# A change to a kernel

A Trainium2 kernel in Tile for eight cores. Each change is traced through the code before it is run; then its result is given, and at the end why.

## The inputs

From the reference program:

~~~python
D_MODEL = 1024
BATCH = 1
SEQ = 512
DEPTH = 1
DEC_BATCH = 1
DEC_SEQ = 1024
PAST_LEN = 128
GRID_W = 64
NA_HEADS = 8
NA_HEAD_DIM = D_MODEL // 16
NA_WIDTH = NA_HEADS * NA_HEAD_DIM
NA_KH_MAX = 8
NA_KW = 16
GLA_HEADS = 4
GLA_KEY_WIDTH = D_MODEL // 4
GLA_VAL_WIDTH = D_MODEL // 2
GLA_DK = GLA_KEY_WIDTH // GLA_HEADS
GLA_DV = GLA_VAL_WIDTH // GLA_HEADS
GLA_GATE_RANK = 16
GLA_GATE_NORMALIZER = 16.0
GLA_CHUNK = 16
D_FF = 4 * D_MODEL
RMS_EPS = 1e-6
IN_WIDTHS = (NA_WIDTH, NA_WIDTH, NA_WIDTH, GLA_KEY_WIDTH, GLA_KEY_WIDTH, GLA_VAL_WIDTH, GLA_VAL_WIDTH, GLA_GATE_RANK, GLA_GATE_RANK, D_MODEL, D_MODEL)
D_IN = sum(IN_WIDTHS)
kernel_name = 'hybrid_na_gla_encoder'
_first_inputs = setup_float32
_narrow_inputs = setup_float32
~~~

The reference program's inputs, by name, type and shape, before any split over the cores:

~~~text
x_prompt: bfloat16 [1, 512, 1024]
x_sample: bfloat16 [1, 1024, 1024]
norm_mix_g: bfloat16 [1, 1024]
w_in: bfloat16 [1, 1024, 5152]
b_in: bfloat16 [1, 5152]
na_rpb: bfloat16 [1, 8, 15, 31]
gk_fwd_w: bfloat16 [1, 16, 256]
gk_fwd_b: bfloat16 [1, 256]
gk_bwd_w: bfloat16 [1, 16, 256]
gk_bwd_b: bfloat16 [1, 256]
gla_norm_g: bfloat16 [1, 128]
w_br_na: bfloat16 [1, 512, 1024]
w_br_gla: bfloat16 [1, 512, 1024]
w_out: bfloat16 [1, 1024, 1024]
norm_mlp_g: bfloat16 [1, 1024]
w_up: bfloat16 [1, 1024, 4096]
w_down: bfloat16 [1, 4096, 1024]
norm_final_g: bfloat16 [1024]
~~~

## The kernel

This version passes the check below. Parts that the changes do not touch are left out, as marked.

~~~python
import concourse.bass as bass
import concourse.tile as tile
from concourse import mybir
from concourse.masks import make_identity
BF = mybir.dt.bfloat16
F32 = mybir.dt.float32
ACT = mybir.ActivationFunctionType
OP = mybir.AluOpType
AX = mybir.AxisListType
EPS = 1e-6
NEG = -1.0e30
ALL = ("core_a", "core_b", "hbm")
def input_shard_spec():
    return {
        "x_prompt": (None, ALL, None),
        "x_sample": (None, ALL, None),
        "na_rpb": (None, ALL, None, None),
        "gk_fwd_w": (None, None, ("core_a", "core_b")),
        "gk_bwd_w": (None, None, ("core_a", "core_b")),
        "gk_fwd_b": (None, ("core_a", "core_b")),
        "gk_bwd_b": (None, ("core_a", "core_b")),
    }
def kernel(tc, ins, outs):
    nc = tc.nc
    PE, DV, SC, GP, SY = nc.tensor, nc.vector, nc.scalar, nc.gpsimd, nc.sync
    groups = [list(range(8))]
    cst = tc.tile_pool(name="cst", bufs=1)
    wp = tc.tile_pool(name="wp", bufs=4)
    sb_cm = tc.tile_pool(name="sb", bufs=1)
    rot_cm = tc.tile_pool(name="rot", bufs=2)
    psp = tc.tile_pool(name="psp", bufs=1, space=bass.MemoryType.PSUM)
    dr = tc.tile_pool(name="dr", bufs=1, space=bass.MemoryType.DRAM)
    with cst as cst, wp as wp, psp as psp, dr as dr:
        sb = sb_cm.__enter__()
        rot = rot_cm.__enter__()
        def mmps():
            return psp.tile([128, 512], F32, name="mm", bufs=3)
        def tpps():
# ... lines 39 to 153 stand in the diff
            SC.activation(out=junk[:n], in_=x[:], func=ACT.Square, accum_out=ss[:n])
            ms = rot.tile([128, 1], F32, name="ms")
            DV.tensor_scalar(out=ms[:n], in0=ss[:n], scalar1=1.0 / 1024, scalar2=EPS, op0=OP.mult, op1=OP.add)
            rs = rot.tile([128, 1], F32, name="rs")
            GP.tensor_tensor(out=rs[:n], in0=ms[:n], in1=mhalf[:n], op=OP.pow)
            un = rot.tile([128, 1024], BF, name="ee", bufs=3)
            DV.tensor_scalar(out=un[:n], in0=x[:], scalar1=rs[:n], scalar2=None, op0=OP.mult)
            return un
# ... lines 162 to 174 stand in the diff
            for hf in range(2):
                ps = tpps()
                pv = ps[:].rearrange("p (k t) -> p k t", k=4)
                for k in range(4):
                    kk = hf * 4 + k
                    PE.transpose(pv[:, k, 64:192], ts[:, kk * 128:(kk + 1) * 128], idn[:])
                    PE.transpose(pv[:, k, 0:64], tp_[:64, kk * 128:(kk + 1) * 128], idn[:64, :64])
                evac(hf, pv)
        def ev_u(hf, pv):
            for k in range(4):
                kk = hf * 4 + k
                if k % 2 == 0:
                    DV.tensor_scalar(out=uT[:, kk, :], in0=pv[:, k, 0:192], scalar1=col[:, kk:kk + 1], scalar2=None, op0=OP.mult)
                else:
                    SC.activation(out=uT[:, kk, :], in_=pv[:, k, 0:192], func=ACT.Copy, scale=col[:, kk:kk + 1])
        def ev_x(hf, pv):
            SC.copy(out=xT[:, hf * 4:hf * 4 + 4, :], in_=pv[:, :, 0:192])
        tok_to_feat(uns, unp, ev_u)
        def proj(ps, lhs):
            for k in range(8):
                PE.matmul(ps, lhsT=lhs(k), rhs=uT[:, k, :], start=k == 0, stop=k == 7)
# ... lines 196 to 204 stand in the diff
        def half_evac(eng, out, pz, a, bcol, scale):
            ap = pz[a * 64:a * 64 + 64, 0:192]
            bc_ = col[a * 64:a * 64 + 64, bcol:bcol + 1]
            if len(out.shape) == 3:
                ap = ap.unsqueeze(1).to_broadcast([64, out.shape[1], 192])
            if eng is SC and scale == 1.0:
                SC.activation(out=out, in_=ap, func=ACT.Identity, bias=bc_)
            else:
                DV.tensor_scalar(out=out, in0=ap, scalar1=bc_, scalar2=scale, op0=OP.add, op1=OP.mult)
        for j in range(4):
            pz = mmps()
            proj(pz[:, 0:192], lambda k: uz[:, 0, k, j * 128:(j + 1) * 128])
            for a in range(2):
                g = 2 * (j % 2) + a
                pr = slice(0, 64) if j < 2 else slice(64, 128)
                half_evac(DV if j < 2 else SC, sA[pr, 2 * g:2 * g + 2, 0, :], pz, a, 20 + j, 0.125 if j < 2 else 1.0)
        for i in range(2):
            for j in range(4):
                pz = mmps()
# ... lines 224 to 234 stand in the diff
                proj(pz[:, 0:192], lambda k: uq[:, i, k, j * 128:(j + 1) * 128])
                for a in range(2):
# ... lines 237 to 244 stand in the diff
            proj(pz[:, 0:192], lambda k: uz[:, 1, k, g * 128:(g + 1) * 128])
            gg = rot.tile([128, 192], F32, name="gg")
            DV.tensor_scalar(out=gg[:], in0=pz[:, 0:192], scalar1=col[:, 28 + g:29 + g], scalar2=None, op0=OP.add)
# ... lines 248 to 254 stand in the diff
                    pz = mmps()
                    proj(pz[:, 0:192], lambda k: ug[i][:, j, k, f * 128:(f + 1) * 128])
# ... lines 257 to 397 stand in the diff
            for j in range(4):
                n = g * 4 + j
# ... lines 400 to 438 stand in the diff
            pv = ps[:].rearrange("p (n t) -> p n t", t=128)
# ... lines 440 to 447 stand in the diff
                ng = 2 if rk == 0 else 3
                nkey = ng * 128
                ks = slice(W0[w], W0[w] + 32)
                if rk == 0:
                    kvw, g0 = nkp[:, :, ks], 0
                else:
                    k0 = (rk - 1) * 4
# ... lines 455 to 461 stand in the diff
                sm = rot.tile([128, 1], F32, name="sm")
                SC.activation(out=P[:, 0:nkey], in_=sp[:, 0:nkey], func=ACT.Exp, bias=mx[:], accum_out=sm[:])
                rc = rot.tile([128, 1], F32, name="rc")
                DV.reciprocal(out=rc[:], in_=sm[:])
                DV.tensor_scalar(out=P[:, 0:nkey], in0=P[:, 0:nkey], scalar1=rc[:], scalar2=None, op0=OP.mult)
                pt = tpps()
                for j in range(ng):
                    PE.transpose(pt[:, j * 128:(j + 1) * 128], P[:, j * 128:(j + 1) * 128], idn[:])
                PT = rot.tile([128, 384], BF, name="PT")
                DV.tensor_copy(out=PT[:, 0:nkey], in_=pt[:, 0:nkey])
                po = atps()
                for j in range(ng):
                    PE.matmul(po[0:64, 0:128], lhsT=vn[:, w, g0 + j, :], rhs=PT[:, j * 128:(j + 1) * 128], start=j == 0, stop=j == ng - 1)
                if rk == 0:
                    SC.copy(out=sB[0:64, :, 16 * w:16 * w + 16], in_=po[0:64, 0:128].rearrange("p (r c) -> p r c", c=16))
                else:
                    s0 = (rk - 1) * 4
                    for par in range(2):
                        a = 64 + par * 64 + 16 * w
                        SC.copy(out=sB[0:64, s0:s0 + 4, a:a + 16],
                                in_=po[0:64, 0:128].rearrange("p (s two c) -> p s two c", two=2, c=16)[:, :, par, :])
        RB = sb.tile([128, 8, 192], BF, name="RB")
        with tc.collective(replica_groups=groups, shared_outs=[RB[:]], sems=1) as cc:
            (r0,) = cc.sems
            n1 = cc.remote_dma_broadcast_einops(RB[:], sB[:], remote_sem=r0, rearrange="R p S f -> S p R f")
            cc.wait_inc(r0, n1, acquire=[RB[:]])
        nao = cst.tile([128, 4, 192], BF, name="nao")
        glo = cst.tile([128, 4, 192], BF, name="glo")
        RBv = RB[:].rearrange("p (j two) t -> p j two t", two=2)
        for hf in range(2):
            DV.tensor_copy(out=glo[hf * 64:hf * 64 + 64], in_=RBv[64:128, :, hf, :])
            DV.tensor_copy(out=nao[hf * 64:hf * 64 + 64], in_=RBv[0:64, :, hf, :])
        rot_cm.__exit__(None, None, None)
        sb_cm.__exit__(None, None, None)
        sb_cm = tc.tile_pool(name="sb2", bufs=1, reuse_waits="tile")
        rot_cm = tc.tile_pool(name="rot2", bufs=2, reuse_waits="tile")
        sb = sb_cm.__enter__()
        rot = rot_cm.__enter__()
        cnt = [0]
        def wnext():
            cnt[0] += 1
            if cnt[0] <= 4:
                return sb.tile([128, 2, 8, 512], BF, name=f"w2_{cnt[0]}")
            return wunit()
        uup = []
# ... lines 507 to 520 stand in the diff
        rg = sb.tile([128, 4, 192], F32, name="rg")
        gln = sb.tile([128, 4, 192], BF, name="gln")
        for hf in range(2):
            ps = atps()
            PE.matmul(ps[:, 0:384], lhsT=ones[:], rhs=sqg[:, 2 * hf:2 * hf + 2, :], start=True, stop=True)
            rv = rg[:, 2 * hf:2 * hf + 2, :]
            SC.activation(out=rv, in_=ps[:, 0:384].rearrange("p (a t) -> p a t", a=2), func=ACT.Ln, scale=1.0 / 128, bias=epsc[:])
            SC.activation(out=rv, in_=rv, func=ACT.Exp, scale=-0.5)
        DV.scalar_tensor_tensor(out=gln[:], in0=glo[:], scalar=gn05[:], in1=rg[:], op0=OP.mult, op1=OP.mult)
        DV.tensor_tensor(out=gln[:], in0=gln[:], in1=sil[:], op=OP.mult)
        mg = sb.tile([128, 8, 192], BF, name="mg")
        ubv = [ubr[:, i].rearrange("p k c -> p (k c)").rearrange("p (k c) -> p k c", k=4) for i in range(2)]
        for f_ in range(8):
            ps = mmps()
            for i, src in enumerate((nao, gln)):
                for k in range(4):
                    PE.matmul(ps[:, i * 192:(i + 1) * 192], lhsT=ubv[i][:, k, f_ * 128:(f_ + 1) * 128], rhs=src[:, k, :], start=k == 0, stop=k == 3)
            mt = rot.tile([128, 2, 192], BF, name="mt")
            DV.scalar_tensor_tensor(out=mt[:], in0=tg[:, f_], scalar=1.0, in1=ps[:, 0:384].rearrange("p (a t) -> p a t", a=2), op0=OP.add, op1=OP.mult)
            DV.tensor_tensor(out=mg[:, f_, :], in0=mt[:, 0, :], in1=mt[:, 1, :], op=OP.add)
        h1 = sb.tile([128, 8, 192], F32, name="h1")
        psn = atps()
        for f_ in range(8):
            ps = mmps()
            for k in range(8):
                PE.matmul(ps[:, 0:192], lhsT=uo[:, f_ // 4, k, (f_ % 4) * 128:(f_ % 4 + 1) * 128], rhs=mg[:, k, :], start=k == 0, stop=k == 7)
            DV.scalar_tensor_tensor(out=h1[:, f_, :], in0=ps[:, 0:192], scalar=0.5, in1=xT[:, f_, :], op0=OP.mult, op1=OP.add)
            sq = rot.tile([128, 192], BF, name="sq")
            SC.activation(out=sq[:], in_=h1[:, f_, :], func=ACT.Square)
            PE.matmul(psn[:, 0:192], lhsT=ones[:], rhs=sq[:], start=f_ == 0, stop=f_ == 7)
        rn = sb.tile([128, 192], F32, name="rn")
        SC.activation(out=rn[:], in_=psn[:, 0:192], func=ACT.Ln, scale=1.0 / 1024, bias=epsc[:])
        SC.activation(out=rn[:], in_=rn[:], func=ACT.Exp, scale=-0.5)
        u2 = sb.tile([128, 8, 192], BF, name="u2")
        for f_ in range(8):
            DV.scalar_tensor_tensor(out=u2[:, f_, :], in0=h1[:, f_, :], scalar=col[:, 48 + f_:49 + f_], in1=rn[:], op0=OP.mult, op1=OP.mult)
        hd = sb.tile([128, 32, 192], BF, name="hd")
        for f_ in range(32):
            ps = mmps()
            u = uup[f_ // 8]
            for k in range(8):
                PE.matmul(ps[:, 0:192], lhsT=u[:, (f_ // 4) % 2, k, (f_ % 4) * 128:(f_ % 4 + 1) * 128], rhs=u2[:, k, :], start=k == 0, stop=k == 7)
            rl_ = rot.tile([128, 192], BF, name="rl_")
            SC.activation(out=rl_[:], in_=ps[:, 0:192], func=ACT.Relu)
            DV.tensor_tensor(out=hd[:, f_, :], in0=rl_[:], in1=rl_[:], op=OP.mult)
        pts, ptp = tpps(), tpps()
        pss, psq = atps(), atps()
        udv = [[u[:, j].rearrange("p k c -> p (k c)").rearrange("p (k c) -> p k c", k=4) for j in range(2)] for u in udn]
        for f_ in range(8):
            ps = mmps()
            for k in range(32):
                PE.matmul(ps[:, 0:192], lhsT=udv[k // 8][(k // 4) % 2][:, k % 4, f_ * 128:(f_ + 1) * 128], rhs=hd[:, k, :], start=k == 0, stop=k == 31)
            h2 = rot.tile([128, 192], F32, name="h2")
            DV.tensor_tensor(out=h2[:], in0=ps[:, 0:192], in1=h1[:, f_, :], op=OP.add)
            sq = rot.tile([128, 192], BF, name="sq")
            SC.activation(out=sq[:], in_=h2[:], func=ACT.Square)
            hg = rot.tile([128, 192], BF, name="hg")
            DV.tensor_scalar(out=hg[:], in0=h2[:], scalar1=col[:, 56 + f_:57 + f_], scalar2=None, op0=OP.mult)
            PE.matmul(pss[:, 0:1], lhsT=sq[:, 64:192], rhs=ones[:, 0:1], start=f_ == 0, stop=f_ == 7)
            PE.matmul(psq[0:64, 0:1], lhsT=sq[:, 0:64], rhs=ones[:, 0:1], start=f_ == 0, stop=f_ == 7)
            PE.transpose(pts[:, f_ * 128:(f_ + 1) * 128], hg[:, 64:192], idn[:])
            PE.transpose(ptp[0:64, f_ * 128:(f_ + 1) * 128], hg[:, 0:64], idn[:])
# ... lines 583 to 593 left out
        with tc.collective(replica_groups=groups, shared_outs=[Es[:], Ep[:]], sems=2) as cc:
            ra, rb = cc.sems
            n1 = cc.remote_dma_broadcast_einops(Es[:], Os[:], remote_sem=ra, repeat="R p f -> S p R f")
            n2 = cc.remote_dma_broadcast_einops(Ep[:], Op[:], remote_sem=rb, repeat="R p f -> S p R f")
            cc.wait_inc(ra, n1, acquire=[Es[:]])
            cc.wait_inc(rb, n2, acquire=[Ep[:]])
        for r in range(8):
            SY.dma_start(out=outs[1][0, r * 128:(r + 1) * 128, :], in_=Es[:, r, :])
        SY.dma_start(out=outs[0][0].rearrange("(r t) d -> t r d", t=64), in_=Ep[:])
        rot_cm.__exit__(None, None, None)
        sb_cm.__exit__(None, None, None)
~~~

## The check

Each version is built for the chip and then run in the instruction-level simulator with its race detector on. The run must end, and the outputs must be finite and agree with the reference within bounds. A version can fail by a data race, a semaphore race, a deadlock, NaN or inf, wrong values, a read of memory that it has not written, or a refusal by the build. The simulator fills memory that was never written with NaN and refuses most reads of bytes that still belong to an earlier tile. Tile gives a tile its slot at its first write; tiles of one tag take their slots in the order in which the code first writes them, while other ready work may be reordered; a deadlock over slots is found when the kernel is built.

## Change 1, to the kernel above

~~~diff
--- before.py
+++ after.py
@@ -39,115 +39,117 @@
             return psp.tile([128, 1024], BF, name="tp", bufs=2)
         def atps():
             return psp.tile([128, 512], F32, name="at", bufs=3)
+        idn = cst.tile([128, 128], BF, name="idn")
+        make_identity(nc, idn[:])
+        V = cst.tile([128, 128], BF, name="V")
+        GP.memset(V[64:96, :], 0.0)
         xs = cst.tile([128, 1024], BF, name="xs")
         xp = cst.tile([64, 1024], BF, name="xp")
         SY.dma_start(out=xs[:], in_=ins["x_sample"][0])
         SY.dma_start(out=xp[:], in_=ins["x_prompt"][0])
-        V = cst.tile([128, 128], BF, name="V")
-        GP.memset(V[:], 0.0)
         b = ins["b_in"]
-        def brow(r0, n, c0, src):
-            GP.dma_start(out=V[r0:r0 + n, c0:c0 + src.shape[1]], in_=src)
-        def b2(c0, n, w):
-            return b[0:1, c0:c0 + n * w].rearrange("o (n w) -> (o n) w", w=w)
+        gw = cst.tile([32, 128], BF, name="gw")
+        GP.memset(gw[:], 0.0)
+        def rows(t):
+            return t.rearrange("o (n w) -> (o n) w", w=128)
+        SC.dma_start(out=V[0:8, :], in_=rows(ins["norm_mix_g"][0:1, :]))
+        SC.dma_start(out=V[8:32, :], in_=rows(b[0:1, 0:3072]))
+        GP.dma_start(out=V[65:66, 0:32], in_=b[0:1, 3072:3104])
+        SY.dma_start(out=V[32:48, :], in_=rows(b[0:1, 3104:5152]))
+        SC.dma_start(out=V[48:56, :], in_=rows(ins["norm_mlp_g"][0:1, :]))
+        SY.dma_start(out=V[56:64, :], in_=ins["norm_final_g"].rearrange("(n w) -> n w", w=128))
+        GP.dma_start(out=V[64:65, :], in_=ins["gla_norm_g"][0:1, :])
+        GP.dma_start(out=V[66:67, 0:64], in_=ins["gk_fwd_b"][0:1, :])
+        GP.dma_start(out=V[66:67, 64:128], in_=ins["gk_bwd_b"][0:1, :])
+        GP.dma_start(out=gw[0:16, 0:64], in_=ins["gk_fwd_w"][0])
+        GP.dma_start(out=gw[16:32, 64:128], in_=ins["gk_bwd_w"][0])
+        hist = []
+        def wdma(out, in_):
+            d = SY.dma_start(out=out, in_=in_)
+            if len(hist) >= 3:
+                tc.add_manual_dep(d.ins, hist[-3].ins.name, mybir.DependencyInfo(mybir.DependencyClass.Sync, mybir.DependencyReason.DATA), reason="pace")
+            hist.append(d)
+        w_in = ins["w_in"][0]
+        def load8(u, src, c0):
+            for h_ in range(2):
+                wdma(u[:, 4 * h_:4 * h_ + 4, :], src[512 * h_:512 * h_ + 512, c0:c0 + 512].rearrange("(k p) c -> p k c", p=128))
+        def as4(u):
+            return u.rearrange("p k c -> p (k c)").rearrange("p (k c) -> p k c", k=4)
+        def load4(u, src):
+            for h_ in range(2):
+                wdma(as4(u)[:, 2 * h_:2 * h_ + 2, :], src[256 * h_:256 * h_ + 256, :].rearrange("(k p) c -> p k c", p=128))
         def wunit():
             return wp.tile([128, 2, 8, 512], BF, name="w")
-        w_in = ins["w_in"][0]
-        def wcols(src, c0):
-            return src[:, c0:c0 + 512].rearrange("(k p) c -> p k c", p=128)
         uz, uw, uq = wunit(), wunit(), wunit()
         ulr = cst.tile([128, 8, 32], BF, name="ulr")
-        SY.dma_start(out=uz[:, 0], in_=wcols(w_in, 1536))
-        SY.dma_start(out=ulr[:], in_=w_in[:, 3072:3104].rearrange("(k p) c -> p k c", p=128))
-        SY.dma_start(out=uw[:, 0], in_=wcols(w_in, 1024))
-        SY.dma_start(out=uw[:, 1], in_=wcols(w_in, 2048))
-        SY.dma_start(out=uq[:, 0], in_=wcols(w_in, 0))
-        SY.dma_start(out=uq[:, 1], in_=wcols(w_in, 512))
-        SY.dma_start(out=uz[:, 1], in_=wcols(w_in, 2560))
+        load8(uz[:, 0], w_in, 1536)
+        wdma(ulr[:], w_in[:, 3072:3104].rearrange("(k p) c -> p k c", p=128))
+        load8(uw[:, 1], w_in, 2048)
+        load8(uw[:, 0], w_in, 1024)
+        load8(uq[:, 0], w_in, 0)
+        load8(uq[:, 1], w_in, 512)
+        load8(uz[:, 1], w_in, 2560)
         ug = []
         for i in range(2):
             u = wunit()
-            SY.dma_start(out=u[:, 0], in_=wcols(w_in, 3104 + 512 * i))
-            SY.dma_start(out=u[:, 1], in_=wcols(w_in, 4128 + 512 * i))
+            load8(u[:, 0], w_in, 3104 + 512 * i)
+            load8(u[:, 1], w_in, 4128 + 512 * i)
             ug.append(u)
         ubr = wunit()
         for i, n in enumerate(("w_br_na", "w_br_gla")):
-            SY.dma_start(out=ubr[:, i].rearrange("p k c -> p (k c)").rearrange("p (k c) -> p k c", k=4),
-                         in_=ins[n][0].rearrange("(k p) c -> p k c", p=128))
+            load4(ubr[:, i], ins[n][0])
         uo = wunit()
         for i in range(2):
-            SY.dma_start(out=uo[:, i], in_=wcols(ins["w_out"][0], 512 * i))
-        brow(0, 8, 0, ins["norm_mix_g"][0:1, :].rearrange("o (n w) -> (o n) w", w=128))
-        brow(8, 24, 0, b2(0, 24, 128))
-        brow(32, 16, 0, b2(3104, 16, 128))
-        brow(48, 8, 0, ins["norm_mlp_g"][0:1, :].rearrange("o (n w) -> (o n) w", w=128))
-        brow(56, 8, 0, ins["norm_final_g"].rearrange("(n w) -> n w", w=128))
-        brow(64, 1, 0, ins["gla_norm_g"][0:1, :])
-        brow(65, 1, 0, b[0:1, 3072:3104])
-        brow(66, 1, 0, ins["gk_fwd_b"][0:1, :])
-        brow(66, 1, 64, ins["gk_bwd_b"][0:1, :])
-        gw = cst.tile([32, 128], BF, name="gw")
-        GP.memset(gw[:], 0.0)
-        GP.dma_start(out=gw[0:16, 0:64], in_=ins["gk_fwd_w"][0])
-        GP.dma_start(out=gw[16:32, 64:128], in_=ins["gk_bwd_w"][0])
-        idn = cst.tile([128, 128], BF, name="idn")
-        make_identity(nc, idn[:])
+            load8(uo[:, i], ins["w_out"][0], 512 * i)
         ones = cst.tile([128, 128], BF, name="ones")
         GP.memset(ones[:], 1.0)
         mhalf = cst.tile([128, 1], F32, name="mhalf")
         GP.memset(mhalf[:], -0.5)
         epsc = cst.tile([128, 1], F32, name="epsc")
         GP.memset(epsc[:], EPS)
-        sg16 = cst.tile([128, 1], F32, name="sg16")
-        GP.memset(sg16[0:64, :], 1.0 / 16)
-        GP.memset(sg16[64:128, :], -1.0 / 16)
-        mexc = cst.tile([128, 1], F32, name="mexc")
-        GP.memset(mexc[0:64, :], 0.0)
-        GP.memset(mexc[64:128, :], -1.0)
-        qsc = cst.tile([128, 1], F32, name="qsc")
-        GP.memset(qsc[0:64, :], 0.125)
-        GP.memset(qsc[64:128, :], 1.0)
-        onesT = sb.tile([128, 1024], BF, name="onesT", tag="st")
-        GP.memset(onesT[:], 1.0)
+        rl = 1440
+        T1 = dr.tile([16, rl], BF, name="T1")
+        ngt = rot.tile([16, rl], BF, name="ee", bufs=3)
+        GP.memset(ngt[:], NEG)
+        GP.dma_start(out=T1[:], in_=ngt[:])
+        t1 = T1[:]
+        rps = ins["na_rpb"][0, 0]
+        def t1_put(c0, n, bk, off, cstep, idx, sstep):
+            GP.dma_start(out=bass.AP(t1.tensor, t1.offset + c0 * rl + bk * 480 + off, [[32, 15], [rl + cstep, n], [1, 16]]),
+                         in_=bass.AP(rps.tensor, rps.offset + idx, [[31, 15], [sstep, n], [1, 16]]))
+        t1_put(0, 8, 0, 0, 0, 15, -1)
+        t1_put(8, 8, 0, 0, 1, 7, 0)
+        t1_put(0, 16, 1, 0, 1, 7, 0)
+        t1_put(0, 8, 2, 8, 1, 7, 0)
+        t1_put(8, 8, 2, 16, 0, 7, -1)
+        bia = [cst.tile([128, 3, 256 if i == 0 else 384], BF, name=f"bia{i}") for i in range(3)]
+        GP.memset(bia[1][:], NEG)
+        GP.memset(bia[2][:], NEG)
+        def bias_row(rk, p, off, dr):
+            GP.dma_start(out=bia[rk][p * 16:(p + 1) * 16, :, off:off + 256],
+                         in_=bass.AP(t1.tensor, t1.offset + dr * 32, [[rl, 16], [480, 3], [1, 256]]))
+        for r in range(8):
+            bias_row(0, r, 0, 7 - r)
+        for r in range(16):
+            dr, rs = (7 - r, 0) if r < 5 else ((3, r - 4) if r < 13 else (15 - r, 8))
+            bias_row(1 + r // 8, r % 8, (rs - 4 * (r // 8)) * 32, dr)
+        rmask = cst.tile([128, 12, 128], BF, name="rmask")
+        GP.memset(rmask[:], 1.0)
+        GP.memset(rmask[:, :, 0:1], 0.0)
         trif = cst.tile([128, 128], BF, name="trif")
         trib = cst.tile([128, 128], BF, name="trib")
         GP.affine_select(out=trif[:], in_=ones[:], pattern=[[1, 128]], compare_op=OP.is_ge, fill=0.0, base=0, channel_multiplier=-1)
         GP.affine_select(out=trib[:], in_=ones[:], pattern=[[-1, 128]], compare_op=OP.is_ge, fill=0.0, base=0, channel_multiplier=1)
-        T1 = dr.tile([16, 3 * 15 * 32], BF, name="T1")
-        ngt = rot.tile([16, 1440], BF, name="ee", bufs=3)
-        GP.memset(ngt[:], NEG)
-        GP.dma_start(out=T1[:], in_=ngt[:])
-        rl = 1440
-        t1 = T1[:]
-        rp = ins["na_rpb"]
-        rps = rp[0, 0]
-        def d_ap(c0, n, bk, off, cstep):
-            return bass.AP(t1.tensor, t1.offset + c0 * rl + bk * 480 + off, [[rl + cstep, n], [32, 15], [1, 16]])
-        def s_ap(idx, n, cstep):
-            return bass.AP(rps.tensor, rps.offset + idx, [[cstep, n], [31, 15], [1, 16]])
-        for c in range(8):
-            GP.dma_start(out=d_ap(c, 1, 0, 0, 0), in_=s_ap(15 - c, 1, 0))
-        GP.dma_start(out=d_ap(8, 8, 0, 0, 1), in_=s_ap(7, 8, 0))
-        GP.dma_start(out=d_ap(0, 16, 1, 0, 1), in_=s_ap(7, 16, 0))
-        GP.dma_start(out=d_ap(0, 8, 2, 8, 1), in_=s_ap(7, 8, 0))
-        for c in range(8, 16):
-            GP.dma_start(out=d_ap(c, 1, 2, 16, 0), in_=s_ap(15 - c, 1, 0))
-        bia = [cst.tile([128, 3, 256 if i == 0 else 384], BF, name=f"bia{i}") for i in range(3)]
-        GP.memset(bia[1][:], NEG)
-        GP.memset(bia[2][:], NEG)
-        def bsrc(dr0, n, rstep):
-            return bass.AP(t1.tensor, t1.offset + dr0 * 32, [[rstep * 32, n], [rl, 16], [480, 3], [1, 256]])
-        def bias_rows(rk, p0, n, off, dr0, rstep):
-            for r in range(n):
-                GP.dma_start(out=bia[rk][(p0 + r) * 16:(p0 + r + 1) * 16, :, off:off + 256],
-                             in_=bass.AP(t1.tensor, t1.offset + (dr0 + rstep * r) * 32, [[rl, 16], [480, 3], [1, 256]]))
-        bias_rows(0, 0, 8, 0, 7, -1)
-        bias_rows(1, 0, 5, 0, 7, -1)
-        for r in range(5, 8):
-            bias_rows(1, r, 1, (r - 4) * 32, 3, 0)
-        for r in range(8, 13):
-            bias_rows(2, r - 8, 1, (r - 8) * 32, 3, 0)
-        bias_rows(2, 5, 3, 128, 2, -1)
+        P1z = sb.tile([128, 12, 128], BF, name="P1z")
+        P2z = sb.tile([128, 12, 128], BF, name="P2z")
+        D1z = sb.tile([128, 12, 2, 128], BF, name="D1z")
+        D2z = sb.tile([128, 12, 2, 128], BF, name="D2z")
+        St = sb.tile([128, 12, 64], F32, name="St")
+        GP.memset(P1z[:, :, 0:64], 0.0)
+        GP.memset(P2z[:, :, 64:128], 0.0)
+        for t in (D1z, D2z):
+            GP.memset(t[:, :, 0, 64:128], 0.0)
+            GP.memset(t[:, :, 1, 0:64], 0.0)
         def norm_tok(x, n):
             junk = rot.tile([128, 1024], BF, name="ee", bufs=3)
             ss = rot.tile([128, 1], F32, name="ss")
@@ -162,13 +164,15 @@
         uns = norm_tok(xs, 128)
         unp = norm_tok(xp, 64)
         vps = tpps()
-        PE.transpose(vps[:, 0:128], V[:], idn[:])
-        col = cst.tile([128, 128], F32, name="col")
-        DV.tensor_copy(out=col[:], in_=vps[:, 0:128])
+        PE.transpose(vps[:, 0:96], V[0:96, :], idn[0:96, 0:96])
+        col = cst.tile([128, 96], F32, name="col")
+        DV.tensor_copy(out=col[:], in_=vps[:, 0:96])
         hb = cst.tile([128, 16], F32, name="hb")
         DV.tensor_scalar(out=hb[:], in0=col[:, 32:48], scalar1=0.5, scalar2=None, op0=OP.mult)
         gn05 = cst.tile([128, 1], F32, name="gn05")
         DV.tensor_scalar(out=gn05[:], in0=col[:, 64:65], scalar1=0.5, scalar2=None, op0=OP.mult)
+        ngkb = cst.tile([128, 1], F32, name="ngkb")
+        DV.tensor_scalar(out=ngkb[:], in0=col[:, 66:67], scalar1=-1.0, scalar2=None, op0=OP.mult)
         uT = cst.tile([128, 8, 192], BF, name="uT")
         xT = cst.tile([128, 8, 192], BF, name="xT")
         def tok_to_feat(ts, tp_, evac):
@@ -196,9 +200,9 @@
         sA = sb.tile([128, 8, 2, 192], BF, name="sA", tag="a6")
         sQ = sb.tile([128, 8, 192], BF, name="sQ", tag="sq")
         sL = sb.tile([32, 192], BF, name="sL")
-        RA = sb.tile([128, 8, 2, 192], BF, name="RA", tag="ra")
-        RQ = sb.tile([128, 8, 192], BF, name="RQ")
-        RL = sb.tile([32, 8, 192], BF, name="RL", tag="rl")
+        RA = sb.tile([128, 2, 1536], BF, name="RA")
+        RQ = sb.tile([128, 1536], BF, name="RQ")
+        RL = sb.tile([32, 1536], BF, name="RL", tag="rl")
         pz = mmps()
         proj(pz[0:32, 0:192], lambda k: ulr[:, k, :])
         DV.tensor_scalar(out=sL[:], in0=pz[0:32, 0:192], scalar1=col[0:32, 65:66], scalar2=None, op0=OP.add)
@@ -224,11 +228,15 @@
                 proj(pz[:, 0:192], lambda k: uw[:, i, k, j * 128:(j + 1) * 128])
                 for a in range(2):
                     half_evac((DV, SC)[a], sA[i * 64:i * 64 + 64, 2 * j + a, 1, :], pz, a, (16, 24)[i] + j, 1.0)
+        SEGS = ((0, 64, 0, 512), (64, 192, 512, 1536))
         with tc.collective(replica_groups=groups, shared_outs=[RL[:], RA[:]], sems=1) as cc:
             (r0,) = cc.sems
-            n1 = cc.remote_dma_broadcast_einops(RL[:], sL[:], remote_sem=r0, repeat="R p f -> S p R f")
-            n2 = cc.remote_dma_broadcast_einops(RA[:].rearrange("p r a f -> p r (a f)"), sA[:].rearrange("p r a f -> p r (a f)"), remote_sem=r0, rearrange="R p S f -> S p R f")
-            cc.wait_inc(r0, n1 + n2, acquire=[RL[:], RA[:]])
+            n_ = 0
+            for a0, a1, b0, b1 in SEGS:
+                n_ += cc.remote_dma_broadcast_einops(RL[:, b0:b1].rearrange("p (r t) -> p r t", r=8), sL[:, a0:a1], remote_sem=r0, repeat="R p t -> S p R t")
+            for a0, a1, b0, b1 in SEGS:
+                n_ += cc.remote_dma_broadcast_einops(RA[:, :, b0:b1].rearrange("p a (r t) -> p a r t", r=8), sA[:, :, :, a0:a1], remote_sem=r0, rearrange="R p S a t -> S p a R t")
+            cc.wait_inc(r0, n_, acquire=[RL[:], RA[:]])
         for i in range(2):
             for j in range(4):
                 pz = mmps()
@@ -237,8 +245,10 @@
                     half_evac((DV, SC)[i], sQ[i * 64:i * 64 + 64, 2 * j + a, :], pz, a, 8 + 4 * i + j, (0.125, 1.0)[i])
         with tc.collective(replica_groups=groups, shared_outs=[RQ[:]], sems=1) as cc:
             (r0,) = cc.sems
-            n1 = cc.remote_dma_broadcast_einops(RQ[:], sQ[:], remote_sem=r0, rearrange="R p S f -> S p R f")
-            cc.wait_inc(r0, n1, acquire=[RQ[:]])
+            n_ = 0
+            for a0, a1, b0, b1 in SEGS:
+                n_ += cc.remote_dma_broadcast_einops(RQ[:, b0:b1].rearrange("p (r t) -> p r t", r=8), sQ[:, :, a0:a1], remote_sem=r0, rearrange="R p S t -> S p R t")
+            cc.wait_inc(r0, n_, acquire=[RQ[:]])
         sil = cst.tile([128, 4, 192], BF, name="sil")
         for g in range(4):
             pz = mmps()
@@ -248,7 +258,7 @@
             tt = rot.tile([128, 192], F32, name="tt")
             SC.activation(out=tt[:], in_=gg[:], func=ACT.Tanh, scale=0.5)
             DV.scalar_tensor_tensor(out=sil[:, g, :], in0=tt[:], scalar=1.0, in1=gg[:], op0=OP.add, op1=OP.mult)
-        tg = cst.tile([128, 8, 2, 192], F32, name="tg")
+        tg = cst.tile([128, 8, 2, 192], BF, name="tg")
         for i in range(2):
             for j in range(2):
                 for f in range(4):
@@ -257,141 +267,91 @@
                     ff = i * 4 + f
                     SC.activation(out=tg[:, ff, j, :], in_=pz[:, 0:192], func=ACT.Tanh, scale=0.5, bias=hb[:, j * 8 + ff:j * 8 + ff + 1])
         tok_to_feat(xs, xp, ev_x)
-        def seq_copy(eng, dst, src):
-            eng.tensor_copy(out=dst[:, 0:512].rearrange("p (r t) -> p r t", r=8), in_=src[:, :, 0:64])
-            eng.tensor_copy(out=dst[:, 512:1536].rearrange("p (r t) -> p r t", r=8), in_=src[:, :, 64:192])
-        qd = sb.tile([128, 1536], BF, name="qd")
-        kd = sb.tile([128, 1536], BF, name="kd")
-        vv = sb.tile([128, 1536], BF, name="vv")
-        nqB = sb.tile([64, 12, 128], BF, name="nqB")
-        vW = sb.tile([128, 4, 24 * 32], BF, name="vW", tag="a6")
-        nk = sb.tile([64, 1536], BF, name="nk")
-        seq_copy(DV, qd[0:64], RA[0:64, :, 0, :])
-        seq_copy(DV, qd[64:128], RA[0:64, :, 0, :])
-        seq_copy(DV, kd[0:64], RA[64:128, :, 0, :])
-        seq_copy(DV, kd[64:128], RA[64:128, :, 0, :])
-        seq_copy(DV, vv[:], RA[:, :, 1, :])
-        zl = rot.tile([128, 1536], F32, name="fd", bufs=4)
-        zm = rot.tile([128, 1536], F32, name="fd", bufs=4)
-        for j, (src, n) in enumerate(((RL[:, :, 0:64], 512), (RL[:, 0:4, 64:192], 512), (RL[:, 4:8, 64:192], 512))):
+        QK1, vv = RA[:, 0], RA[:, 1]
+        QK2 = sb.tile([128, 1536], BF, name="QK2")
+        def ftile():
+            return rot.tile([128, 1536], F32, name="fd", bufs=4)
+        def etile():
+            return rot.tile([128, 1536], BF, name="ee", bufs=3)
+        def v12(t):
+            return t[:].rearrange("p (n t) -> p n t", t=128)
+        def v24(t):
+            return t[:].rearrange("p (n t) -> p n t", t=64)
+        def bc(t, n):
+            return t[:].unsqueeze(2).to_broadcast([128, t.shape[1], n])
+        sp_ = ftile()
+        for j in range(3):
             pz = atps()
-            PE.matmul(pz[:, :], lhsT=gw[:], rhs=src, start=True, stop=True)
             sl = slice(j * 512, (j + 1) * 512)
-            SC.activation(out=zl[:, sl], in_=pz[:], func=ACT.Abs, bias=col[:, 66:67])
-            DV.tensor_scalar(out=zm[:, sl], in0=pz[:], scalar1=col[:, 66:67], scalar2=0.0, op0=OP.add, op1=OP.min)
-        SC.activation(out=zl[:], in_=zl[:], func=ACT.Exp, scale=-1.0)
-        SC.activation(out=zl[:], in_=zl[:], func=ACT.Ln, bias=1.0)
-        DV.tensor_tensor(out=zm[:], in0=zm[:], in1=zl[:], op=OP.subtract)
-        scn = rot.tile([128, 1536], F32, name="fd", bufs=4)
-        DV.tensor_tensor_scan(out=scn[:, 0:512], data0=onesT[:, 0:512], data1=zm[:, 0:512], initial=0.0, op0=OP.mult, op1=OP.add)
-        DV.tensor_tensor_scan(out=scn[:, 512:1536], data0=onesT[:, 0:1024], data1=zm[:, 512:1536], initial=0.0, op0=OP.mult, op1=OP.add)
-        cc_ = rot.tile([128, 1536], F32, name="fd", bufs=4)
-        DV.scalar_tensor_tensor(out=cc_[:], in0=zm[:], scalar=mexc[:], in1=scn[:], op0=OP.mult, op1=OP.add)
-        DV.tensor_scalar(out=cc_[:], in0=cc_[:], scalar1=sg16[:], scalar2=None, op0=OP.mult)
-        bR = sb.tile([128, 12], F32, name="bR")
-        bL = sb.tile([128, 12], F32, name="bL")
+            PE.matmul(pz[:, :], lhsT=gw[:], rhs=RL[:, sl], start=True, stop=True)
+            SC.activation(out=sp_[:, sl], in_=pz[:], func=ACT.Softplus, scale=-1.0, bias=ngkb[:])
+        X = ftile()
+        DV.tensor_tensor_scan(out=X[:], data0=rmask[:].rearrange("p n t -> p (n t)"), data1=sp_[:], initial=0.0, op0=OP.mult, op1=OP.add)
+        bT = sb.tile([128, 12], F32, name="bT")
         bM = sb.tile([128, 12], F32, name="bM")
         bD = sb.tile([128, 24], F32, name="bD")
-        s12 = scn[:].rearrange("p (n t) -> p n t", t=128)
-        s24 = scn[:].rearrange("p (n t) -> p n t", t=64)
-        DV.tensor_scalar(out=bR[:], in0=s12[:, :, 127], scalar1=sg16[:], scalar2=None, op0=OP.mult)
-        DV.tensor_scalar(out=bM[:], in0=s12[:, :, 63], scalar1=sg16[:], scalar2=None, op0=OP.mult)
-        DV.tensor_scalar(out=bD[:], in0=s24[:, :, 31], scalar1=sg16[:], scalar2=None, op0=OP.mult)
-        DV.memset(bL[:], 0.0)
-        DV.tensor_copy(out=bL[:, 1:4], in_=bR[:, 0:3])
-        DV.tensor_copy(out=bL[:, 5:12], in_=bR[:, 4:11])
-        bQ = sb.tile([128, 12], F32, name="bQ")
-        bK = sb.tile([128, 12], F32, name="bK")
-        DV.tensor_copy(out=bQ[0:64], in_=bL[0:64])
-        DV.tensor_copy(out=bQ[64:128], in_=bR[64:128])
-        DV.tensor_copy(out=bK[0:64], in_=bR[0:64])
-        DV.tensor_copy(out=bK[64:128], in_=bL[64:128])
         dc = sb.tile([128, 12], F32, name="dc")
-        DV.tensor_tensor(out=dc[:], in0=bR[:], in1=bL[:], op=OP.subtract)
-        SC.activation(out=dc[:], in_=dc[:], func=ACT.Abs)
-        SC.activation(out=dc[:], in_=dc[:], func=ACT.Exp, scale=-1.0)
-        c12 = cc_[:].rearrange("p (n t) -> p n t", t=128)
-        c24 = cc_[:].rearrange("p (n t) -> p n t", t=64)
-        def bc(t, n):
-            return t[:].unsqueeze(2).to_broadcast([128, t.shape[1], n])
-        def ftile(nm):
-            return rot.tile([128, 1536], F32, name="fd", bufs=4)
-        def etile(nm):
-            return rot.tile([128, 1536], BF, name="ee", bufs=3)
-        qI = sb.tile([128, 1536], BF, name="qI", tag="rl")
-        kE = sb.tile([128, 1536], BF, name="kE")
-        q1 = sb.tile([128, 12, 128], BF, name="q1")
-        k1z = sb.tile([128, 12, 128], BF, name="k1z")
-        qD = sb.tile([128, 1536], BF, name="qD")
-        kDz = sb.tile([128, 12, 2, 128], BF, name="kDz", tag="ra")
-        GP.memset(k1z[:], 0.0)
-        GP.memset(kDz[:], 0.0)
-        v12 = lambda t: t[:].rearrange("p (n t) -> p n t", t=128)
-        f = ftile("k")
-        DV.tensor_tensor(out=v12(f), in0=bc(bK, 128), in1=c12, op=OP.subtract)
-        e = etile("k")
-        SC.activation(out=e[:], in_=f[:], func=ACT.Exp)
-        DV.tensor_tensor(out=kE[:], in0=kd[:], in1=e[:], op=OP.mult)
-        f = ftile("D")
-        DV.tensor_tensor(out=f[:].rearrange("p (n t) -> p n t", t=64), in0=c24, in1=bc(bD, 64), op=OP.subtract)
-        DV.tensor_scalar(out=f[:], in0=f[:], scalar1=40.0, scalar2=-40.0, op0=OP.min, op1=OP.max)
-        e = etile("D")
-        SC.activation(out=e[:], in_=f[:], func=ACT.Exp)
-        DV.tensor_tensor(out=qD[:], in0=qd[:], in1=e[:], op=OP.mult)
-        e = etile("D2")
-        SC.activation(out=e[:], in_=f[:], func=ACT.Exp, scale=-1.0)
-        for hf in range(2):
-            sl = slice(hf * 64, hf * 64 + 64)
-            DV.tensor_tensor(out=kDz[:, :, hf, sl], in0=v12(kd)[:, :, sl], in1=v12(e)[:, :, sl], op=OP.mult)
-        f = ftile("1")
-        DV.tensor_tensor(out=v12(f), in0=c12, in1=bc(bM, 128), op=OP.subtract)
-        SC.activation(out=f[:], in_=f[:], func=ACT.Abs)
-        e = etile("1")
-        SC.activation(out=e[:], in_=f[:], func=ACT.Exp, scale=-1.0)
-        DV.tensor_tensor(out=q1[0:64, :, 64:128], in0=v12(qd)[0:64, :, 64:128], in1=v12(e)[0:64, :, 64:128], op=OP.mult)
-        DV.tensor_tensor(out=q1[64:128, :, 0:64], in0=v12(qd)[64:128, :, 0:64], in1=v12(e)[64:128, :, 0:64], op=OP.mult)
-        DV.tensor_tensor(out=k1z[0:64, :, 0:64], in0=v12(kd)[0:64, :, 0:64], in1=v12(e)[0:64, :, 0:64], op=OP.mult)
-        DV.tensor_tensor(out=k1z[64:128, :, 64:128], in0=v12(kd)[64:128, :, 64:128], in1=v12(e)[64:128, :, 64:128], op=OP.mult)
-        f = ftile("q")
-        DV.tensor_tensor(out=v12(f), in0=c12, in1=bc(bQ, 128), op=OP.subtract)
-        e = etile("q")
-        SC.activation(out=e[:], in_=f[:], func=ACT.Exp)
-        DV.tensor_tensor(out=qI[:], in0=qd[:], in1=e[:], op=OP.mult)
+        GP.tensor_copy(out=bT[:], in_=v12(X)[:, :, 127])
+        GP.tensor_copy(out=bM[:], in_=v12(X)[:, :, 63])
+        DV.tensor_copy(out=bD[:, 0:24], in_=v24(X)[:, :, 31])
+        DV.tensor_tensor(out=X[64:128, :], in0=X[64:128, :], in1=sp_[64:128, :], op=OP.subtract)
+        GP.tensor_copy(out=dc[0:64, :], in_=bT[0:64, :])
+        for lo, L in ((0, 4), (4, 8)):
+            for i in range(L):
+                GP.tensor_copy(out=dc[64:128, lo + i:lo + i + 1], in_=bT[64:128, lo + L - 1 - i:lo + L - i])
+        SC.activation(out=dc[:], in_=dc[:], func=ACT.Exp, scale=-1.0 / 16)
+        GP.tensor_copy(out=QK2[0:64, :], in_=QK1[64:128, :])
+        GP.tensor_copy(out=QK2[64:128, :], in_=QK1[0:64, :])
+        P1 = sb.tile([128, 1536], BF, name="P1", tag="rl")
+        P2 = sb.tile([128, 1536], BF, name="P2")
+        e = etile()
+        SC.activation(out=e[:], in_=X[:], func=ACT.Exp, scale=-1.0 / 16)
+        DV.tensor_tensor(out=P1[:], in0=QK1, in1=e[:], op=OP.mult)
+        f = ftile()
+        DV.tensor_tensor(out=v12(f), in0=v12(X), in1=bc(bT, 128), op=OP.subtract)
+        e = etile()
+        SC.activation(out=e[:], in_=f[:], func=ACT.Exp, scale=1.0 / 16)
+        DV.tensor_tensor(out=P2[:], in0=QK2[:], in1=e[:], op=OP.mult)
+        q1v = QK1.rearrange("p (n t) -> p n t", t=128)
+        f = ftile()
+        DV.tensor_tensor(out=v24(f), in0=v24(X), in1=bc(bD, 64), op=OP.subtract)
+        DV.tensor_scalar(out=f[:], in0=f[:], scalar1=640.0, scalar2=-640.0, op0=OP.min, op1=OP.max)
+        for sgn, dst, src in ((-1.0, D1z, q1v), (1.0, D2z, v12(QK2))):
+            e = etile()
+            SC.activation(out=e[:], in_=f[:], func=ACT.Exp, scale=sgn / 16)
+            for hf in range(2):
+                sl = slice(hf * 64, hf * 64 + 64)
+                DV.tensor_tensor(out=dst[:, :, hf, sl], in0=src[:, :, sl], in1=v12(e)[:, :, sl], op=OP.mult)
+        f = ftile()
+        DV.tensor_tensor(out=v12(f)[:, :, 0:64], in0=v12(X)[:, :, 0:64], in1=bc(bM, 64), op=OP.subtract)
+        DV.tensor_tensor(out=v12(f)[:, :, 64:128], in0=bc(bM, 64), in1=v12(X)[:, :, 64:128], op=OP.subtract)
+        e = etile()
+        SC.activation(out=e[:], in_=f[:], func=ACT.Exp, scale=1.0 / 16)
+        DV.tensor_tensor(out=P1z[:, :, 64:128], in0=q1v[:, :, 64:128], in1=v12(e)[:, :, 64:128], op=OP.mult)
+        DV.tensor_tensor(out=P2z[:, :, 0:64], in0=v12(QK2)[:, :, 0:64], in1=v12(e)[:, :, 0:64], op=OP.mult)
         vT = sb.tile([128, 12, 64], BF, name="vT")
         kT = sb.tile([128, 12, 128], BF, name="kT")
-        for h0 in (0, 8):
-            n = min(8, 12 - h0)
-            ps = tpps()
-            pv = ps[:].rearrange("p (n t) -> p n t", t=128)
-            for j in range(n):
-                PE.transpose(pv[:, j, :], vv[:, (h0 + j) * 128:(h0 + j + 1) * 128], idn[:])
-            SC.copy(out=vT[:, h0:h0 + n, :], in_=pv[:, 0:n, 64:128])
-        for h0 in (0, 8):
-            n = min(8, 12 - h0)
-            ps = tpps()
-            pv = ps[:].rearrange("p (n t) -> p n t", t=128)
-            for j in range(n):
-                PE.transpose(pv[:, j, :], kE[:, (h0 + j) * 128:(h0 + j + 1) * 128], idn[:])
-            SC.copy(out=kT[:, h0:h0 + n, :], in_=pv[:, 0:n, :])
-        kv = []
-        for h0 in (0, 8):
-            n = min(8, 12 - h0)
+        for src, dst, c0 in ((vv, vT[:], 64), (P1[:], kT[:, :, 64:128], 64), (P2[:], kT[:, :, 0:64], 0)):
+            for h0 in (0, 8):
+                n = min(8, 12 - h0)
+                ps = tpps()
+                pv = ps[:].rearrange("p (n t) -> p n t", t=128)
+                for j in range(n):
+                    PE.transpose(pv[:, j, :], src[:, (h0 + j) * 128:(h0 + j + 1) * 128], idn[:])
+                SC.copy(out=dst[:, h0:h0 + n, :], in_=pv[:, 0:n, c0:c0 + 64])
+        for lo, L in ((0, 4), (4, 8)):
             ps = atps()
             pv = ps[:].rearrange("p (n t) -> p n t", t=64)
-            for j in range(n):
-                PE.matmul(pv[:, j, :], lhsT=kT[:, h0 + j, :], rhs=vT[:, h0 + j, :], start=True, stop=True)
-            for j in range(n):
-                kv.append(pv[:, j, :])
-        St = sb.tile([128, 12, 64], F32, name="St", tag="st")
-        GP.memset(St[:], 0.0)
-        for lo, hi in ((0, 4), (4, 12)):
-            for i in range(hi - lo - 1):
-                n = lo + i
-                DV.scalar_tensor_tensor(out=St[0:64, n + 1, :], in0=St[0:64, n, :], scalar=dc[0:64, n:n + 1], in1=kv[n][0:64], op0=OP.mult, op1=OP.add)
-                n = hi - 1 - i
-                DV.scalar_tensor_tensor(out=St[64:128, n - 1, :], in0=St[64:128, n, :], scalar=dc[64:128, n:n + 1], in1=kv[n][64:128], op0=OP.mult, op1=OP.add)
+            for i in range(L - 1):
+                nf, nb_ = lo + i, lo + L - 1 - i
+                PE.matmul(pv[0:64, i, :], lhsT=kT[:, nf, 0:64], rhs=vT[:, nf, :], start=True, stop=True)
+                PE.matmul(pv[64:128, i, :], lhsT=kT[:, nb_, 64:128], rhs=vT[:, nb_, :], start=True, stop=True)
+            DV.tensor_copy(out=St[:, lo + 1, :], in_=pv[:, 0, :])
+            for i in range(1, L - 1):
+                DV.scalar_tensor_tensor(out=St[:, lo + i + 1, :], in0=St[:, lo + i, :], scalar=dc[:, lo + i:lo + i + 1], in1=pv[:, i, :], op0=OP.mult, op1=OP.add)
         Sb = sb.tile([128, 12, 64], BF, name="Sb")
-        SC.copy(out=Sb[:], in_=St[:])
+        SC.copy(out=Sb[:, 1:4], in_=St[:, 1:4])
+        SC.copy(out=Sb[:, 5:12], in_=St[:, 5:12])
         sB = sb.tile([128, 8, 192], BF, name="sB", tag="sq")
         for g in range(3):
             pf, pb, po = atps(), atps(), atps()
@@ -400,39 +360,43 @@
                 fv, bv = pf[:, j * 128:(j + 1) * 128], pb[:, j * 128:(j + 1) * 128]
                 for hf in range(2):
                     sl = slice(hf * 64, hf * 64 + 64)
-                    ts = slice(n * 128 + hf * 64, n * 128 + hf * 64 + 64)
-                    PE.matmul(fv[:, sl], lhsT=kDz[0:64, n, hf, :], rhs=qD[0:64, ts], start=True, stop=hf == 0)
+                    PE.matmul(fv[:, sl], lhsT=D2z[0:64, n, hf, :], rhs=D1z[0:64, n, hf, sl], start=True, stop=hf == 0)
                     if hf == 1:
-                        PE.matmul(fv[:, sl], lhsT=k1z[0:64, n, :], rhs=q1[0:64, n, sl], start=False, stop=True)
+                        PE.matmul(fv[:, sl], lhsT=P2z[0:64, n, :], rhs=P1z[0:64, n, sl], start=False, stop=True)
                 for hf in range(2):
                     sl = slice(hf * 64, hf * 64 + 64)
-                    ts = slice(n * 128 + hf * 64, n * 128 + hf * 64 + 64)
-                    PE.matmul(bv[:, sl], lhsT=kDz[64:128, n, hf, :], rhs=qD[64:128, ts], start=True, stop=hf == 1)
+                    PE.matmul(bv[:, sl], lhsT=D1z[64:128, n, hf, :], rhs=D2z[64:128, n, hf, sl], start=True, stop=hf == 1)
                     if hf == 0:
-                        PE.matmul(bv[:, sl], lhsT=k1z[64:128, n, :], rhs=q1[64:128, n, sl], start=False, stop=True)
+                        PE.matmul(bv[:, sl], lhsT=P1z[64:128, n, :], rhs=P2z[64:128, n, sl], start=False, stop=True)
             af = rot.tile([128, 4, 128], BF, name="af")
             ab = rot.tile([128, 4, 128], BF, name="ab")
             DV.tensor_tensor(out=af[:], in0=pf[:].rearrange("p (n t) -> p n t", t=128), in1=trif[:].unsqueeze(1).to_broadcast([128, 4, 128]), op=OP.mult)
             DV.tensor_tensor(out=ab[:], in0=pb[:].rearrange("p (n t) -> p n t", t=128), in1=trib[:].unsqueeze(1).to_broadcast([128, 4, 128]), op=OP.mult)
+            lo, L = (0, 4) if g == 0 else (4, 8)
             for j in range(4):
                 n = g * 4 + j
+                i = n - lo
                 ov = po[0:64, j * 128:(j + 1) * 128]
-                PE.matmul(ov, lhsT=Sb[:, n, :], rhs=qI[:, n * 128:(n + 1) * 128], start=True, stop=False)
-                PE.matmul(ov, lhsT=vT[:, n, :], rhs=af[:, j, :], start=False, stop=False)
-                PE.matmul(ov, lhsT=vT[:, n, :], rhs=ab[:, j, :], start=False, stop=True)
+                cs = slice(n * 128, (n + 1) * 128)
+                todo = [(vT[:, n, :], af[:, j, :]), (vT[:, n, :], ab[:, j, :])]
+                if i > 0:
+                    todo.append((Sb[0:64, n, :], P1[0:64, cs]))
+                if i < L - 1:
+                    todo.append((Sb[64:128, lo + L - 1 - i, :], P2[64:128, cs]))
+                for m, (l_, r_) in enumerate(todo):
+                    PE.matmul(ov, lhsT=l_, rhs=r_, start=m == 0, stop=m == len(todo) - 1)
             if g == 0:
                 SC.copy(out=sB[64:128, :, 0:64], in_=po[0:64, :].rearrange("p (r t) -> p r t", r=8))
             else:
                 SC.copy(out=sB[64:128, (g - 1) * 4:g * 4, 64:192], in_=po[0:64, :].rearrange("p (r t) -> p r t", r=4))
-        DV.tensor_copy(out=nqB[:, 0:4, :].rearrange("p w (r c) -> p r w c", c=16), in_=RQ[0:64, :, 0:64].rearrange("p r (w c) -> p r w c", c=16))
-        for i in range(2):
-            for par in range(2):
-                DV.tensor_copy(out=nqB[:, 4 + 4 * i:8 + 4 * i, :].rearrange("p w (s two c) -> p s two w c", two=2, c=16)[:, :, par],
-                               in_=RQ[0:64, 4 * i:4 * i + 4, 64 + par * 64:128 + par * 64].rearrange("p r (w c) -> p r w c", c=16))
-        seq_copy(DV, nk[:], RQ[64:128])
+        nqB = sb.tile([128, 12, 128], BF, name="nqB")
+        vW = sb.tile([128, 4, 24 * 32], BF, name="vW", tag="a6")
+        for i in range(3):
+            DV.tensor_copy(out=nqB[64:128, 4 * i:4 * i + 4, :].rearrange("p w (r c) -> p r w c", c=16),
+                           in_=RQ[0:64, 512 * i:512 * i + 512].rearrange("p (r w c) -> p r w c", w=4, c=16))
         W0 = (0, 8, 24, 32)
         vn = sb.tile([128, 4, 6, 64], BF, name="vn")
-        vvr = vv[:].rearrange("p (r c) -> p r c", c=64)
+        vvr = vv.rearrange("p (r c) -> p r c", c=64)
         for w in range(4):
             DV.tensor_copy(out=vW[:, w].rearrange("p (r c) -> p r c", c=32), in_=vvr[:, :, W0[w]:W0[w] + 32])
             ps = tpps()
@@ -440,8 +404,8 @@
             for gi in range(6):
                 PE.transpose(pv[:, gi, :], vW[:, w, gi * 128:(gi + 1) * 128], idn[:])
             SC.copy(out=vn[:, w], in_=pv[:, 0:6, 0:64])
-        nkp = nk[:, 0:512].rearrange("p (r c) -> p r c", c=64)
-        nks = nk[:, 512:1536].rearrange("p (r c) -> p r c", c=64)
+        nkp = RQ[64:128, 0:512].rearrange("p (r c) -> p r c", c=64)
+        nks = RQ[64:128, 512:1536].rearrange("p (r c) -> p r c", c=64)
         for rk in range(3):
             for w in range(4):
                 bk = (0, 1, 1, 2)[w]
@@ -455,7 +419,7 @@
                     kvw, g0 = nks[:, k0:k0 + 12, ks], 2 + (rk - 1)
                 sp = atps()
                 PE.matmul(sp[:, 0:nkey], lhsT=idn[:], rhs=bia[rk][:, bk, :], start=True, stop=False)
-                PE.matmul(sp[:, 0:nkey], lhsT=nqB[:, rk * 4 + w, :], rhs=kvw, start=False, stop=True)
+                PE.matmul(sp[:, 0:nkey], lhsT=nqB[64:128, rk * 4 + w, :], rhs=kvw, start=False, stop=True)
                 mx = rot.tile([128, 1], F32, name="mx")
                 DV.tensor_reduce(out=mx[:], in_=sp[:, 0:nkey], axis=AX.X, op=OP.max, negate=True)
                 P = rot.tile([128, 384], BF, name="P")
@@ -507,14 +471,13 @@
         for i in range(4):
             u = wnext()
             for j in range(2):
-                SY.dma_start(out=u[:, j], in_=wcols(ins["w_up"][0], 1024 * i + 512 * j))
+                load8(u[:, j], ins["w_up"][0], 1024 * i + 512 * j)
             uup.append(u)
         udn = []
         for i in range(4):
             u = wnext()
             for j in range(2):
-                SY.dma_start(out=u[:, j].rearrange("p k c -> p (k c)").rearrange("p (k c) -> p k c", k=4),
-                             in_=ins["w_down"][0, (2 * i + j) * 512:(2 * i + j + 1) * 512, :].rearrange("(k p) c -> p k c", p=128))
+                load4(u[:, j], ins["w_down"][0, (2 * i + j) * 512:(2 * i + j + 1) * 512, :])
             udn.append(u)
         sqg = sb.tile([128, 4, 192], BF, name="sqg")
         DV.tensor_tensor(out=sqg[:], in0=glo[:], in1=glo[:], op=OP.mult)
~~~

### Trace

1. Hunks in order.
 - Constants: `idn` moves up. `V` is zeroed only on rows 64:96 and filled from the SC, GP and SY queues. Weight loads go through `wdma` with a pacing dependency. `onesT`, `sg16`, `mexc` and `qsc` go; `rmask`, `P1z`, `P2z`, `D1z`, `D2z` and `St` arrive. `T1` and `bia` are refilled by new helpers.
 - `col` shrinks to 96 columns; `ngkb` is new.
 - `RA`, `RQ` and `RL` become sequence-ordered and are sent in segments.
 - `tg` becomes BF.
 - The gate uses Softplus and a resetting scan; the state is packed forward/backward; the output matmuls use K=64 slices.
 - `nqB` moves to partitions 64:128, and `nk` becomes a view of `RQ`.
 - The later weight loads use `load8`/`load4`.

2. Is any part of `V[0:96]` unwritten? The DMAs cover rows 0:8, 8:32, 32:48, 48:56 and 56:64 in full. Rows 64:96 come from the memset, with 64, 65 and 66 partly overwritten afterwards. The transpose reads only 0:96, and the largest `col` column used is 66. Every byte has a writer.

3. Weight loads. `load8` with h_=1 puts source rows 512:1024 into k 4:8. `load4` with h_=1 puts rows 256:512 into k 2:4 of the four-row view. Both match the old layouts. Each pacing edge names `hist[-3]`, an older DMA. Slots of tag `w`: uz, uw, uq and ug0 take the four; ug1 waits for uw, whose two halves are queued before it. No pacing edge points forward, and uw's readers do not need ug1's load, so no cycle forms there.

4. Bias table. `t1_put(0, 8, 0, 0, 0, 15, -1)` gives c=0 source 15 and c=7 source 8, as `15 - c` did; `t1_put(8, 8, 2, 16, 0, 7, -1)` gives 7 down to 0. The highest source element is 14*31+15+15=464 of 465. The Trainium skill does not say that a DRAM source may not step by -1. Rows: r=4 gives dr 3, offset 0; r=7 gives dr 3, offset 96; r=8 gives offset 0; r=13 gives dr 2, offset 128. All equal the old calls. The loop rebinds `dr`, but `T1` is already allocated and no later printed line calls the pool.

5. Collectives. `sA[:, :, :, a0:a1]` goes to `RA[:, :, b0:b1]` viewed as p a r t: 8*64=512 and 8*128=1024 columns fill 1536. One semaphore is waited on for the sum of all four counts, so a partial count cannot pass it. `RQ` does the same with two.

6. Space: the added large `sb` tiles are P1z, P2z, St, QK2 and P2 at 3072 bytes each and D1z, D2z at 6144, in all 27648. Removed large ones: qd, kd, vv, nk, kE, q1, k1z, qD and the `st` slot, also 27648. `rmask` adds 3072 and `tg` frees 6144. It fits.

7. Gate. `sp_` = softplus(-(z+b)), which is minus log-sigmoid. `rmask` is 0 at t=0 of each 128-chunk, so `X` is an inclusive sum per chunk. `bT`, `bM` and `bD` read it before the backward half has `sp_` subtracted. ScalarE evaluates activation tables; the skill's abridged function list does not name Softplus, which settles nothing. Tag `fd`: the fifth tile reuses `sp_`'s slot after the subtraction.

8. Algebra. `QK1` is q over k and `QK2` is k over q. Forward `P1` = q·exp(-X/16) and `P2` = k·exp((X-bT)/16). Backward `P1` = k·exp(-X/16) with exclusive X and `P2` = q·exp((X-bT)/16). These equal the old `qI` and `kE`. `D1z` and `D2z` keep the old clamp (640/16=40). Their off halves are zeroed, and so are `P1z` 0:64 and `P2z` 64:128, so no unwritten byte reaches `lhsT`.

9. State. For lo=4, L=8: i=0 puts kv of chunk 4 in rows 0:64 and kv of chunk 11 in rows 64:128, and `St[:, 5]` is the copy. i=1 uses `dc[:, 5]`, whose backward half is `bT` of chunk 10. i=6 writes `St[:, 11]`. `Sb` copies 1:4 and 5:12; uses are index n for i>0 and lo+L-1-i for i<L-1, all at least lo+1. Slots 0 and 4 are never read. The two kv writes differ in column quadrants and have K=128, so their bank is safe.

10. Output product. For g=0, j=1: n=1, i=1, L=4. `todo` holds two K=128 products, then `(Sb[0:64, n, :], P1[0:64, cs])`, then `(Sb[64:128, lo + L - 1 - i, :], P2[64:128, cs])`. All write `ov = po[0:64, 128:256]`. Accumulation flags are right: start only at m=0. Does anything separate the last two? Their operands start at partitions 0 and 64, so they occupy disjoint row groups of 64 rows, and both write the same bank, quadrants and columns. Matmuls of one tiling mode in different row groups run together in the array. The Trainium skill's PSUM page says different row tiles cannot access the same bank at once, that software must synchronise them, and that two such TensorE writes raise `PSUM_COLLISION` or give silently wrong sums. Tile gives two TensorE instructions queue order only, which is not enough across row tiles.

11. Is it closed elsewhere? No wait or other matmul stands between m=2 and m=3. At i=0 and i=L-1 only one K=64 product exists; interior chunks 1, 2 and 5 to 10 all have both. The old code used K=128 for `Sb` and `qI`, and kept row halves apart in `pf` and `pb`; the new loop loses that separation. `pf` and `pb` themselves remain separate tiles.

12. Attention. `nqB[64:128]` is written in three blocks of 8 rows of 64, and its rhs views are `RQ[64:128]`: partitions match. A K=128 bias product precedes the K=64 one at row 64; their row groups overlap, unlike step 10's pair.

13. Weighing. Indices, layouts, slots and algebra close. The unclosed place is the pair of back-to-back writes from row tiles 0 and 64 into one `po` bank, present on every schedule that keeps code order. Whether the detector flags two writes of one engine is the doubt; Softplus is a smaller one. The forecast is a PSUM bank conflict in the output product.

Verdict before the run: it fails with a data race (chance of passing: 42 in 100).

### Result

The version failed with a data race.

~~~text
concourse.bass_interp.WorkerRaceCondition: Worker process crashed during simulation: 1 (exit code 1), 3 (exit code 1), 4 (exit code 1), 5 (exit code 1), 6 (exit code 1)
Worker 1 raised bass_rust.PsumBankConflict: PSUM bank conflict (core 0): PE WRITE(at_930) and the earlier PE WRITE(at_930) both use PSUM bank 6, partitions 0-31, and nothing orders them: the earlier instruction is PE instruction #930 and engine PE is only synchronized with PE instructions through #900. PSUM collision: two Tensor Engine matmuls from different row tiles (stationary operands at SBUF partitions 64 and 0, tiling mode 64x64) write the same PSUM bank quadrant (partitions 0-63 and 0-63) without ordering. The PE array runs different row tiles of one tiling mode concurrently; on trn2 th [cut]
Prior Instruction I-961 :  PE Matmult out=[dt.float32@at_930_set:[[512, 64], [1, 128]]] in=[dt.bfloat16@P2_815_set+98304:[[1536, 64], [1, 128]], dt.bfloat16@Sb_924_set+49344:[[768, 64], [1, 64]]] start_tensor_calc=False stop_tensor_calc=True tile_size=(64, 64) tile_position=(64, 0) ldweights=False  layer=timed_kernel
Current Instruction I-964 :  PE Matmult out=[dt.float32@at_930_set+128:[[512, 64], [1, 128]]] in=[dt.bfloat16@P1_814_set+128:[[1536, 64], [1, 128]], dt.bfloat16@Sb_924_set+64:[[768, 64], [1, 64]]] start_tensor_calc=False stop_tensor_calc=False tile_size=(64, 64) tile_position=(0, 0) ldweights=False  layer=timed_kernel
Prior Instruction Traceback:
File "kernel.py", line 387, in kernel
PE.matmul(ov, lhsT=l_, rhs=r_, start=m == 0, stop=m == len(todo) - 1)
Current Instruction Traceback:
File "kernel.py", line 387, in kernel
PE.matmul(ov, lhsT=l_, r
~~~

## Trying a fix

Step 10 found it: `po` gets row tiles 64 and 0. I-961 is j=0's `Sb[64:128, 3]` product (49344 = 64*768+3*64); I-964 is j=1's `Sb[0:64, 1]` product. To the detector, two K=128 products between them order nothing. Every `po` product must span all rows.

~~~diff
--- before.py
+++ after.py
@@ -350,7 +350,11 @@
             for i in range(1, L - 1):
                 DV.scalar_tensor_tensor(out=St[:, lo + i + 1, :], in0=St[:, lo + i, :], scalar=dc[:, lo + i:lo + i + 1], in1=pv[:, i, :], op0=OP.mult, op1=OP.add)
-        Sb = sb.tile([128, 12, 64], BF, name="Sb")
-        SC.copy(out=Sb[:, 1:4], in_=St[:, 1:4])
-        SC.copy(out=Sb[:, 5:12], in_=St[:, 5:12])
+        Sb = sb.tile([128, 12, 2, 64], BF, name="Sb")
+        DV.memset(Sb[64:128, :, 0, :], 0.0)
+        DV.memset(Sb[0:64, :, 1, :], 0.0)
+        for hf in range(2):
+            sl = slice(hf * 64, hf * 64 + 64)
+            SC.copy(out=Sb[sl, 1:4, hf, :], in_=St[sl, 1:4, :])
+            SC.copy(out=Sb[sl, 5:12, hf, :], in_=St[sl, 5:12, :])
         sB = sb.tile([128, 8, 192], BF, name="sB", tag="sq")
         for g in range(3):
@@ -381,7 +385,7 @@
                 todo = [(vT[:, n, :], af[:, j, :]), (vT[:, n, :], ab[:, j, :])]
                 if i > 0:
-                    todo.append((Sb[0:64, n, :], P1[0:64, cs]))
+                    todo.append((Sb[:, n, 0, :], P1[:, cs]))
                 if i < L - 1:
-                    todo.append((Sb[64:128, lo + L - 1 - i, :], P2[64:128, cs]))
+                    todo.append((Sb[:, lo + L - 1 - i, 1, :], P2[:, cs]))
                 for m, (l_, r_) in enumerate(todo):
                     PE.matmul(ov, lhsT=l_, rhs=r_, start=m == 0, stop=m == len(todo) - 1)
~~~

All products into `po` now have K=128, so no two row tiles meet in its bank. The zeroed half of each `Sb` block cancels the other direction's rows of `P1` and `P2`, which are written and finite, since their exponents are not positive. `pf` stays on row 0, `pb` and `nqB` on row 64, in separate tiles. `Sb` grows by 1536 bytes, below the 3072 net freed in step 6. A fault hidden in the attention or the later loads is the main risk. Chance of passing: 82 in 100.

The patched version passed the check.

The run confirms that the `po` conflict is gone and that no other fault shows in the simulator; the patched version was not run on a chip. The patch cures the fault: both state products span 128 rows against zeroed halves, with no wait added. It gives up the 64-row products and takes 1536 more bytes per partition for `Sb`. "Every `po` product must span all rows" is too strong: a separate PSUM tile per row tile would also do.

## Why change 1 failed

Without a wait or an explicit drain between them, row tiles of one tiling mode are kept apart by PSUM bank and quadrant, not by column. The rule stands in the message and on the Trainium skill's PSUM page. Before the change, 128-row state products kept it. A chip is at risk: chunk 1's own adjacent pair fits the page's case of status 1004 (4 or more fp32 columns per matmul; these write 128); chip not run. Whether full products separate the reported pair there stays open.

The trace in hindsight. Step 10 decided it and found the cause. It named the pair inside chunk 1 (m=2, m=3). The reported pair spans chunks 0 and 1, which steps 10, 11 and 13 missed by looking only at "back-to-back writes"; chunk 0's single 64-row product is already the earlier party.

Step 2 is false in "64, 65 and 66 partly overwritten": row 64 receives 128 values and row 66 both halves of 64; only row 65 is partial, with 32. Its conclusion stands.

The result settles step 13's doubt: the detector does flag two writes of one engine. The patched version keeps Softplus and the -1 source steps, so step 7's and step 4's doubts close for build and simulator only.

To carry over. When a change splits an accumulation into products on 64-row operand halves, list every write to that PSUM bank and quadrant, across loop trips and columns too, and check that no two of one tiling mode come from different row tiles without a wait or an explicit drain. Full-height products between them did not count as order here.
